# A change to a kernel

A Trainium2 kernel in raw Bass. Each change is traced through the code before it is run; then its result is given, and at the end why.

## The inputs

From the reference program:

~~~python
D_MODEL = 1024
BATCH = 1
SEQ = 256
DEPTH = 1
N_MEM = 256
MIX_WIDTH = D_MODEL
ML_HEADS = 4
ML_WIDTH = MIX_WIDTH // 2
ML_HEAD_DIM = ML_WIDTH // ML_HEADS
ML_CHUNK = 64
ML_CONV = 4
SWA_HEAD_DIM = 64
SWA_WIDTH = MIX_WIDTH - ML_WIDTH
SWA_HEADS = SWA_WIDTH // SWA_HEAD_DIM
SWA_KV_HEADS = SWA_HEADS // 4
SWA_GROUP = SWA_HEADS // SWA_KV_HEADS
SWA_KV_WIDTH = SWA_KV_HEADS * SWA_HEAD_DIM
WINDOW = 128
BLOCK = 128
REL_BUCKETS = 32
REL_MAX_DIST = 128
XA_HEADS = 4
XA_HEAD_DIM = D_MODEL // XA_HEADS
D_FF = 256 * ((8 * D_MODEL // 3 + 255) // 256)
FFN_CONV = 3
ALPHA = (2.0 * DEPTH) ** 0.25
BETA = (8.0 * DEPTH) ** -0.25
EPS = 1e-5
IN_SPLITS = (2 * ML_WIDTH, 3 * ML_WIDTH, 4 * ML_WIDTH, 4 * ML_WIDTH + ML_HEADS, 4 * ML_WIDTH + 2 * ML_HEADS, 4 * ML_WIDTH + 2 * ML_HEADS + SWA_WIDTH, 4 * ML_WIDTH + 2 * ML_HEADS + SWA_WIDTH + SWA_KV_WIDTH)
N_IN = IN_SPLITS[-1] + SWA_KV_WIDTH
f32 = jnp.float32
SC_WIDTH = D_MODEL // 4
SC_GROUPS = 4
SC_KERNEL = 3
def setup_inputs(seed=0):
    out = dict(first_inputs(seed))
    for name, value in second_inputs(seed + 1).items():
        if name != "x":
            out[name + "_2"] = value
    return out
def setup_inputs(seed=0):
    import zlib
    import numpy as np
    out = dict(_drawn_inputs(seed))
    spreads = {}
    factors = {'ml_conv_b': 8.0,
     'ml_i_bias': 42.468,
     'ml_norm_g': 4.99,
     'swa_sinks': 8.0,
     'ffn_conv_b': 5.156,
     'ssm_conv_b_2': 8.0,
     'ssm_d_2': 4.127,
     'ssm_norm_w_2': 5.217}
    for name, (base, spread) in spreads.items():
        noise = np.random.default_rng([zlib.crc32(name.encode()), seed]).standard_normal(out[name].shape)
        drawn = base * np.exp(spread * noise) if base else spread * noise
        out[name] = __import__('jax').numpy.asarray(drawn.astype(out[name].dtype))
    for name, factor in factors.items():
        out[name] = (out[name] * factor).astype(out[name].dtype)
    return out
~~~

## The kernel

This version passes the check below. Parts that the changes do not touch are left out, as marked.

~~~python
from contextlib import ExitStack
import numpy as np
import concourse.bass as bass
from concourse import mybir
F32 = mybir.dt.float32
F32R = mybir.dt.float32r
ALU = mybir.AluOpType
ACT = mybir.ActivationFunctionType
AX = mybir.AxisListType.X
T = 256
ALPHA = 2.0 ** 0.25
LN_EPS = 1e-5
RMS_EPS = 1e-6
BIG = 1e30
HALF = 4
NRAW = 6
NHL = 4
AHEAD = 3
VEC = {}
# ... lines 20 to 34 left out
class Queue:
    def __init__(self, sem):
        self.sem, self.n, self.todo, self.seen = sem, 0, [], {}
    def wait(self, *tokens):
        need = {}
        for t in tokens:
            if t is not None:
                k = id(t[0])
                if t[1] > self.seen.get(k, 0) and t[1] > need.get(k, (None, 0))[1]:
                    need[k] = t
        for k, (sem, v) in need.items():
            self.seen[k] = v
            self.todo.append(lambda e, s=sem, v=v: e.wait_ge(s, v))
    def do(self, fn, *tokens, inc=True):
        self.wait(*tokens)
        if not inc:
            self.todo.append(fn)
            return None
        self.n += 1
        self.todo.append(lambda e: fn(e).then_inc(self.sem, 1))
        return (self.sem, self.n)
    def now(self):
        return (self.sem, self.n)
class Bank:
    def __init__(self, ap):
        self.ap, self.free, self.held = ap, [], False
class Banks:
    def __init__(self, banks):
        self.banks, self.i = banks, 0
    def get(self):
        while True:
            b = self.banks[self.i % len(self.banks)]
            self.i += 1
            if not b.held:
                return b
def build(nc, A, out):
    with ExitStack() as ctx:
        def sb(name, cols, dt=F32):
            return ctx.enter_context(nc.sbuf_tensor(name, [128, cols], dt))
        def sem(name):
            return ctx.enter_context(nc.semaphore(name))
        PE, AC, DV, SP, GP = (Queue(sem(n)) for n in ("s_pe", "s_act", "s_dve", "s_sp", "s_pool"))
        con = sb("con", NC_)
        vec = sb("vec", NV)
        raw = sb("raw", NRAW * 1024)
# ... lines 80 to 89 stand in the diff
        FA = sb("FA", FA_N)
        SMALL = sb("small", 448)
        CB = sb("cb", 1024)
        bk = [Bank(ctx.enter_context(nc.psum_tensor(f"ps{i}", [128, 512], F32))[:, :]) for i in range(8)]
        lin, att = Banks(bk[0:3]), Banks(bk[3:8])
        ROWS = [SQ[:, i // 2, (i % 2) * T:(i % 2 + 1) * T] for i in range(4)] + [st[:, i, :] for i in range(3)]
        at = [0]
        def fa(blocks):
            v = FA[:, at[0] * 256:(at[0] + blocks) * 256]
            at[0] += blocks
            assert at[0] * 256 <= FA_N, at[0]
            return v
        def fat(blocks):
            return fa(blocks).rearrange("p (k t) -> p k t", t=T)
        def C(name, n=128, p=128):
            return con[0:p, CON[name]:CON[name] + n]
        def V(name, i=0, n=1, p=128):
            return vec[0:p, VEC[name] + i:VEC[name] + i + n]
        def act(o, i, f, *w, **kw):
            return AC.do(lambda e: e.activation(o, i, f, **kw), *w)
        def tt(o, a, b, op, *w):
            return DV.do(lambda e: e.tensor_tensor(o, a, b, op), *w)
        def ts(o, a, s1, s2, op0, op1, *w):
            if op1 is None:
                return DV.do(lambda e: e.tensor_scalar(o, a, s1, None, op0), *w)
            return DV.do(lambda e: e.tensor_scalar(o, a, s1, s2, op0, op1), *w)
        def stt(o, a, s, b, op0, op1, *w):
            return DV.do(lambda e: e.scalar_tensor_tensor(out=o, in0=a, scalar=s, in1=b, op0=op0, op1=op1), *w)
        def copy(o, i, *w):
            return DV.do(lambda e: e.tensor_copy(o, i), *w)
        def recip(o, i, *w):
            return DV.do(lambda e: e.reciprocal(o, i), *w)
        def rstd(o, v, eps, *w):
            t = ts(o, v, eps, None, ALU.add, None, *w)
            return t, recip(o, o, act(o, o, ACT.Sqrt, t))
        def mm(o, l, r, *w, start=True, stop=True, inc=False):
            return PE.do(lambda e: e.matmul(o, l, r, start=start, stop=stop, skip_group_check=True), *w, inc=inc)
# ... lines 127 to 129 left out
        def dma(o, i, *w, s=None, q=None):
# ... lines 131 to 134 left out
            q.wait(*w)
            q.todo.append(lambda e: e.dma_start(o, i).then_inc(s, 16))
# ... lines 137 to 139 left out
        t_x = t_xs[-1]
# ... lines 141 to 150 left out
        def add(key, w, c0, kt, mod=0, spread=False):
# ... lines 152 to 158 left out
        def add2(key, w, c0, key1, w1, c1, kt=8, mod=0):
# ... lines 160 to 163 left out
        def add_wide(key, w, c0, kt, mod=0):
            for k0 in range(0, kt, 2):
                part = (slice(0, 128), slice(0, 2), slice(0, 512),
# ... lines 167 to 175 left out
        for c in range(2):
            for k0 in (0, 4):
                parts = [(slice(0, 128), slice(0, 4), slice(128 * g, 128 * g + 128),
# ... lines 179 to 182 left out
        for k0 in (0, 4):
# ... lines 184 to 189 left out
        for c in range(4):
            plan.append(((("wout", c), 0), plain(w_out, 256 * c, 0, 4), 4, True))
            parts = [(slice(64 * g, 64 * g + 64), slice(0, 4), slice(0, 256),
# ... lines 193 to 241 left out
        hfree = [[] for _ in range(NHL)]
# ... lines 243 to 251 left out
        def load():
# ... lines 253 to 258 left out
            for ps, ks, cs, src in plan[i][1] if plan[i][3] is not None else ():
                rval[s] += 16
                dma(rawv(s, plan[i][3])[ps, ks, cs], src, *rfree[s], s=rsem[s])
# ... lines 262 to 265 left out
        t_vec = dma(vec[:, :], A["vecs"])
        t_con = dma(con[:, :], A["consts"])
# ... lines 268 to 274 left out
        def stage(later=False):
# ... lines 276 to 281 left out
            key, _, n, kind = plan[i]
# ... lines 283 to 286 left out
            src = rawv(s, kind)[:, 0:n, :]
            if kind:
                h = nhl[0] % NHL
                nhl[0] += 1
                hi, lo, fr = hlv(hir, h, kind)[:, 0:n, :], hlv(lor, h, kind)[:, 0:n, :], hfree[h]
                assert fr is not None, "its last reader is not issued yet"
                hfree[h] = None
            else:
                h = None
                hi, lo, fr = HIH[:, key[1]:key[1] + n, :], HIL[:, key[1]:key[1] + n, :], []
# ... lines 297 to 326 left out
        def weights(key, k0):
            i = take(key, k0)
            h, a, b = where[i]
            kind = plan[i][3]
            return h, hlv(hir, h, kind), hlv(lor, h, kind), a, b
        class Inp:
            def __init__(self, hi, lo):
                self.hi, self.lo, self.tok, self.free = hi, lo, {}, []
            def put(self, k, n, src, *w):
                a = act(self.hi[:, k:k + n, :], src, ACT.Copy, *w, *self.free)
                b = tt(self.lo[:, k:k + n, :], src, self.hi[:, k:k + n, :].bitcast(F32), ALU.subtract,
                       a, *w, *self.free)
                for j in range(k, k + n):
                    self.tok[j] = (a, b)
                return b
        def three(o, lh, ll, rh, rl, start, stop, low=None):
            mm(o, lh, rh, start=start, stop=False)
            a, b = (ll, rh), (lh, rl)
            mm(o, *a, start=False, stop=False)
            PE.wait(low)
            return PE.do(lambda e: e.matmul(o, *b, start=False, stop=stop, skip_group_check=True), inc=stop)
        def run(g):
            while True:
                try:
                    next(g)
                except StopIteration as e:
                    return e.value
        def linears(keys, kt, x, outs=None):
            return run(linears_g(keys, kt, x, outs))
        def linears_g(keys, kt, x, outs=None):
            bs = [lin.get() for _ in keys]
# ... lines 358 to 361 left out
            done = [None] * len(keys)
            for b in bs:
                PE.wait(*b.free)
            for k0 in range(0, kt, HALF):
                n = min(HALF, kt - k0)
                ws = [weights(key, k0) for key in keys]
                for k in range(n):
                    kk = k0 + k
                    last = kk == kt - 1
                    for c, (h, hi, lo, ta, tb) in enumerate(ws):
                        PE.wait(ta, tb, x.tok[kk][0])
                        if oo[c][0][1] == "t":
                            PE.wait(x.tok[kk][1])
                        for o, kind, *rest in oo[c]:
                            if kind == "f":
                                cv = rest[0]
                                done[c] = three(o, cv(hi, k), cv(lo, k), x.hi[:, kk, :], x.lo[:, kk, :], first[c], last,
                                                x.tok[kk][1])
                            else:
                                tk = slice(rest[0] * 128, rest[0] * 128 + 128)
                                cv = rest[1]
                                done[c] = three(o, x.hi[:, kk, tk], x.lo[:, kk, tk], cv(hi, k), cv(lo, k), first[c], last)
                            first[c] = False
                        if k == n - 1:
                            if not last:
                                fn = PE.todo.pop()
                                hfree[h] = [PE.do(fn)]
                            else:
                                hfree[h] = [done[c]]
                if k0 + HALF < kt:
                    yield
            return list(zip(bs, done))
        def wide_g(key, kt, x):
            bs = [lin.get() for _ in range(2)]
            done = [None] * 2
            for k0 in range(0, kt, 2):
                h, hi, lo, ta, tb = weights(key, k0)
                for k in range(2):
                    kk = k0 + k
                    PE.wait(ta, tb, *x.tok[kk])
                    for m in range(2):
                        if kk == 0:
                            PE.wait(*bs[m].free)
                        tk = slice(m * 128, m * 128 + 128)
                        done[m] = three(bs[m].ap, x.hi[:, kk, tk], x.lo[:, kk, tk], hi[:, k, :], lo[:, k, :], kk == 0, kk == kt - 1)
                hfree[h] = [PE.do(PE.todo.pop()) if done[1] is None else done[1]]
# ... lines 408 to 413 stand in the diff
            r = yield from linears_g([key], kt, x, outs)
            return r[0]
        def wide2(ap):
            return ap.rearrange("p (b t) -> p b t", t=T)
        xin = Inp(INH, INL)
        for t, (k, n) in zip(t_xs, ((0, 2), (2, 2), (4, 4))):
            xin.put(k, n, X[:, k:k + n, :], t)
            if k == 0:
                stage()
        def split(name, *w):
            src, hi, lo = vec[:, VEC[name]:VEC[name] + 64], HIH[:, 20, 0:64], HIL[:, 20, 0:64]
            a = act(hi, src, ACT.Copy, t_vec, *w)
            b = tt(lo, src, hi.bitcast(F32), ALU.subtract, a, *w)
            return (*(v.rearrange("p (k c) -> p k c", c=8) for v in (hi, lo)), (a, b))
        def conv2(o, ps, K, wname, bname, nb, i, *w):
            wv = lambda j, b: V(wname, j * nb + i + b)
            t = [None, None]
            for b in range(2):
                p = ps[:, b * T:(b + 1) * T]
                t[b] = act(o[:, b, :], p, ACT.Identity, *w, scale=wv(K - 1, b), bias=V(bname, i + b))
            t = [t[1], t[1]]
            for s in range(1, K):
                for b in range(2):
                    p = ps[:, b * T:(b + 1) * T]
                    t[b] = stt(o[:, b, s:T], p[:, 0:T - s], wv(K - 1 - s, b), o[:, b, s:T],
# ... lines 439 to 443 left out
        QK = fat(8)
        VM = fa(4).rearrange("p (m c) -> p m c", m=2)
        OG = fat(4)
        SQT = fat(4)
# ... lines 448 to 451 left out
        UC = SMALL[:, 0:8].rearrange("p (m h) -> p m h", m=2)
        def bias_table():
# ... lines 454 to 460 left out
            sv = nc.dram_tensor("toeplitz", [16, 8, 384], F32).ap()
            t = dma(sv.rearrange("r h n -> (r h) n"), gv, t, q=GP)
            ts_ = []
            for i in range(8):
                src = bass.AP(tensor=sv.tensor, offset=127 - 16 * i, ap=[[8 * 384 - 1, 16], [384, 8], [1, 256]])
# ... lines 466 to 471 left out
        wh, wl, tw = split("w_if")
        silu = None
        for c in range(4):
# ... lines 475 to 482 left out
            if c == 1:
                g = lin.get()
                PE.wait(*g.free, *tw)
# ... lines 486 to 507 left out
        mix = Inp(HIH[:, 8:16, :], HIL[:, 8:16, :])
# ... lines 509 to 511 left out
        def projections():
# ... lines 513 to 540 left out
            for c in range(2):
                two = yield from wide_g(("kv", 4 + c), 8, mem)
# ... lines 543 to 551 left out
        PE.wait(t9, t_con, *b.free)
        for m in range(2):
            t = tr(b.ap[:, 4 * m:4 * m + 4], U[:, m * 128:m * 128 + 128], con[0:4, 0:4], inc=(m == 1))
        PE.wait(t_fm)
# ... lines 556 to 560 left out
        b.free = [t_uc, t_em]
# ... lines 562 to 567 left out
        def mlstm(hp):
            AR, EM, DN = ml_arenas[hp]
            fr = t_bi
            h0 = 2 * hp
            bm = att.get()
            PE.wait(*bm.free, t10)
            for h in range(2):
                tm = mm(bm.ap[:, h * T:(h + 1) * T], con[0:4, h0 + h:h0 + h + 1].to_broadcast([4, 128]), Mx, inc=h == 1)
# ... lines 576 to 581 left out
            tw = None
            for h in range(2):
                act(AR[:, h, 0:256], AR[:, h, 0:256], ACT.Exp, a3, t_uc, *fr, scale=-1.0, bias=UC[:, 0, h0 + h:h0 + h + 1])
                tw = act(AR[:, h, 256:384], AR[:, h, 256:384], ACT.Exp, scale=-1.0, bias=UC[:, 1, h0 + h:h0 + h + 1])
            yield 1
            b0, b1 = att.get(), att.get()
            PE.wait(*t_qk.values(), *b0.free)
            for h in range(2):
                t = mm(b0.ap[:, h * T:(h + 1) * T], QK[:, 4 + h0 + h, 0:128], QK[:, h0 + h, :], inc=h == 1)
            PE.wait(*b1.free)
            for h in range(2):
                tb = mm(b1.ap[:, h * 128:(h + 1) * 128], QK[:, 4 + h0 + h, 128:256], QK[:, h0 + h, 128:256], inc=h == 1)
# ... lines 594 to 600 left out
            PE.wait(tS, t_v, *bd.free)
# ... lines 602 to 608 left out
            PE.wait(*bn.free)
            for h in range(2):
                cs = slice((h0 + h) * 128, (h0 + h + 1) * 128)
# ... lines 612 to 629 left out
            tq = act(DN, EM, ACT.Square, tc, td)
            yield 1
            bv = att.get()
            PE.wait(tq, *bv.free)
# ... lines 634 to 647 left out
        def swa(gg, at0, fr, bo):
            at[0] = at0
            LG = fa(6).rearrange("p (j n) -> p j n", j=4)
# ... lines 651 to 655 left out
            PE.wait(*b0.free, got["sq"], got["skv"])
# ... lines 657 to 661 left out
            for jj in range(2):
                b1 = att.get()
                PE.wait(*b1.free)
# ... lines 665 to 670 left out
            ta = DV.do(lambda e: e.tensor_reduce(mx[:, 0, :], LG[:, :, 0:128], AX, ALU.max), tl)
            ta = DV.do(lambda e: e.tensor_reduce(mx[:, 1, :], LG[:, :, 128:384], AX, ALU.max))
# ... lines 673 to 693 left out
            for x in range(3):
                bt = att.get()
                PE.wait(*bt.free, tpr)
                for j in range(4):
                    t = tr(bt.ap[:, j * 128:(j + 1) * 128], LG[:, j, x * 128:(x + 1) * 128], C("ident"), inc=j == 3)
                tpt = act(PT[:, x, :, :], bt.ap.rearrange("p (j q) -> p j q", j=4), ACT.Copy, t, *fr)
                bt.free = [tpt]
            yield 1
            PE.wait(tpt, *bo[0].free, *bo[1].free)
            mm(bo[0].ap[P, :], SVT[:, 0, P], PT[:, 0, :, :])
            mm(bo[1].ap[P, :], SVT[:, 0, P], PT[:, 1, :, :], start=True, stop=False)
            to = mm(bo[1].ap[P, :], SVT[:, 1, P], PT[:, 2, :, :], start=False, stop=True, inc=True)
            got["att", gg] = to
        def swa_end(bo):
            for n in range(2):
                tq = copy(SQT[:, :, n * 128:(n + 1) * 128], bo[n].ap.rearrange("p (j q) -> p j q", j=4), got["att", 0], got["att", 1])
                bo[n].free, bo[n].held = [tq], False
            mix.put(4, 4, SQT, tq)
        def rotate(gens, filler):
            gens = list(gens)
            while gens:
                for g in list(gens):
                    n = next(g, None)
                    if n is None:
                        gens.remove(g)
                    for _ in range(n or 0):
                        next(filler, None)
        fill = projections()
        rotate([mlstm(0), mlstm(1)], fill)
        fr = [PE.now(), DV.now(), AC.now()]
        bo = [att.get(), att.get()]
        for b in bo:
            b.held = True
        rotate([swa(0, tmp0, fr, bo), swa(1, base, fr, bo)], fill)
# ... lines 728 to 736 stand in the diff
        stb = {}
        sumf = [[]]
        XS_SUM = st[:, 0:2, :]
        DG = st[:, 2:4, :].rearrange("p a (m n) -> p a m n", m=2)
        SN = SMALL[:, 424:436]
        o1024 = con[:, CON["o1024"]:CON["o1024"] + 1]
        def preload(fn):
            act(SN[0:1, 11:12], con[0:1, CON["ones"]:CON["ones"] + 1], fn, t_con)
        def part(a, q, i, *w):
            b, n = stb["b"].ap, stb["n"]
            for which, v in ((0, a), (1, q)):
                if v is None:
                    continue
                PE.wait(w[which])
                for m in range(2):
                    col = (2 * which + m) * n + i
                    t = mm(b[:, col:col + 1], v[:, m * 128:(m + 1) * 128], o1024, inc=m == 1)
            return t
# ... lines 755 to 761 stand in the diff
                stb["q"], stb["m"] = q, t
                return q
            if c < 3:
                stb["q"] = tt(SQ[:, 0, :], SQ[:, 0, :], SQ[:, 1, :], ALU.add, q, stb["q"])
                sqf[1] = [stb["q"]]
                if mean:
                    prev = X[:, 0:2, :] if c == 1 else XS_SUM
                    stb["m"] = tt(XS_SUM, prev, src, ALU.add, t, stb["m"], *sumf[0])
                if c == 2:
                    tq = tt(SQ[:, 0, 0:T], SQ[:, 0, 0:T], SQ[:, 0, T:2 * T], ALU.add, stb["q"])
                    tm = tt(st[:, 0, :], st[:, 0, :], st[:, 1, :], ALU.add, stb["m"]) if mean else None
                    def early():
                        open_stats(2)
                        sqf[0] = sumf[0] = [part(st[:, 0, :] if mean else None, SQ[:, 0, 0:T], 0, tm, tq)]
# ... lines 776 to 796 stand in the diff
            if plan[staged[0]:] and plan[staged[0]][3] is True and hfree[nhl[0] % NHL] is not None:
                low = stage(later=True)
            b, n = stb["b"], stb["n"]
            bm = None
            lo = 0 if mean else 2
            a = DV.do(lambda e: e.tensor_reduce(SN[:, lo:4], b.ap[:, lo * n:4 * n].rearrange("p (c i) -> p c i", i=n), AX,
                                                ALU.add), t)
            b.free = [a]
            if mean:
                a = tt(SN[:, 8:10], SN[:, 0:2], SN[:, 0:2], ALU.mult, a)
                a = stt(SN[:, 2:4], SN[:, 2:4], eps, SN[:, 8:10], ALU.add, ALU.subtract, a)
                a = ts(SN[:, 2:4], SN[:, 2:4], eps, None, ALU.max, None, a)
            else:
                a = ts(SN[:, 2:4], SN[:, 2:4], eps, None, ALU.add, None, a)
            q = act(SN[:, 4:6], SN[:, 2:4], ACT.Sqrt, a)
            if mean:
                bm = spread(SN[:, 0:2], 0)
            recip(SN[:, 6:8], SN[:, 4:6], q)
            br = spread(SN[:, 6:8], 1)
            if low:
                low()
            return bm, br
# ... lines 819 to 825 stand in the diff
                k, n = u
                d = dst(k, n)
                for i in range(n):
                    if inp is not None:
                        x = ts(d[:, i, :], d[:, i, :], gcol(k + i), bcol(k + i), ALU.mult, ALU.add, a, t_vec, h)
                    else:
                        x = act(d[:, i, :], d[:, i, :], ACT.Identity, a, t_vec, scale=gcol(k + i), bias=bcol(k + i))
                if inp is None:
                    fin.update({k + i: x for i in range(n)})
                    return x
                x = tt(inp.lo[:, k:k + n, :], d, inp.hi[:, k:k + n, :].bitcast(F32), ALU.subtract, x, h, *inp.free)
                for i in range(n):
                    inp.tok[k + i] = (h, x)
                if dfree is not None:
                    dfree[k // 2 % 2] = [x]
                return x
            for k, n in UNITS:
                d = dst(k, n)
                a = src(k, n)
                fr = dfree[k // 2 % 2] if dfree is not None else []
                if bm is not None:
                    t = tt(d, a, over(bm[0].ap[:, 0:T], n), ALU.subtract, bm[1], *w, *fr)
                    bm[0].free = [t]
                    t = tt(d, d, over(br.ap[:, 0:T], n), ALU.mult, tr_, t)
                else:
                    t = tt(d, a, over(br.ap[:, 0:T], n), ALU.mult, tr_, *w, *(ready[k + i] for i in range(n)), *fr)
                br.free = [t]
                if inp is not None:
                    for i in range(n):
                        h = act(inp.hi[:, k + i, :], d[:, i, :], ACT.Identity, t, t_vec, *inp.free,
                                scale=gcol(k + i), bias=bcol(k + i))
                else:
                    h = square(k, n, d, t)
                if inp is None:
                    held.append(((k, n), t, h))
                    continue
# ... lines 862 to 867 stand in the diff
            for p in held[:3]:
                tail(*p)
            sqp["rest"] = [lambda p=p: tail(*p) for p in held[3:]]
            return fin
        def layer_norm(gn, bn, inp, t, square=None):
# ... lines 873 to 885 stand in the diff
        PY = fa(4).rearrange("p (s m q) -> p s m q", s=2, m=2)
# ... lines 887 to 897 stand in the diff
        def xattn():
            lg = {}
            pr = {}
            pf = [[], []]
            yf = [[], []]
            for i in range(6):
                if i < 4:
                    h = i
                    b = att.get()
                    PE.wait(*b.free, tqc[h], *t_kc)
                    for n in range(2):
                        for d in range(2):
                            t = mm(b.ap[:, n * T:(n + 1) * T], QC[:, 2 * h + d, n * 128:(n + 1) * 128], KC[:, 2 * h + d, :],
                                   start=d == 0, stop=d == 1, inc=(n == 1 and d == 1))
                    mxx, nmx, rsx = (SX[:, 32 * h + 2 * k:32 * h + 2 * k + 2] for k in range(3))
                    t = DV.do(lambda e, b=b, mxx=mxx: e.tensor_reduce(mxx, wide2(b.ap), AX, ALU.max), t, *ph)
                    t = ts(nmx, mxx, -0.0625, None, ALU.mult, None, t)
                    for n in range(2):
                        te = act(PX[:, h % 2, n, :], b.ap[:, n * T:(n + 1) * T], ACT.Exp, t, *pf[h % 2], *ph, scale=0.0625,
                                 bias=nmx[:, n:n + 1], accum_out=rsx[:, n:n + 1])
                    b.free = [te]
                    t = recip(rsx, rsx, te)
                    for n in range(2):
                        t2_ = ts(PX[:, h % 2, n, :], PX[:, h % 2, n, :], rsx[:, n:n + 1], None, ALU.mult, None, t)
                    lg[h] = t2_
                if 1 <= i < 5:
                    h = i - 1
                    b = att.get()
                    PE.wait(*b.free, lg[h])
                    for m in range(2):
                        for n in range(2):
                            t = tr(b.ap[:, m * T + n * 128:m * T + n * 128 + 128], PX[:, h % 2, n, m * 128:m * 128 + 128],
                                   C("ident"), inc=(m == 1 and n == 1))
                    pf[h % 2] = [t]
                    pr[h] = act(PY[:, h % 2, :, :], wide2(b.ap), ACT.Copy, t, *yf[h % 2])
                    b.free = [pr[h]]
                if i >= 2:
                    h = i - 2
                    b = att.get()
                    PE.wait(*b.free, pr[h])
                    for d in range(2):
                        for m in range(2):
                            t = mm(b.ap[:, d * T:(d + 1) * T], VC[:, m, h * 256 + d * 128:h * 256 + d * 128 + 128],
                                   PY[:, h % 2, m, :], start=m == 0, stop=m == 1, inc=(d == 1 and m == 1))
                    yf[h % 2] = [t]
                    t = copy(OCF[:, 2 * h:2 * h + 2, :], wide2(b.ap), t, *ph)
# ... lines 944 to 966 stand in the diff
        def hid_put(c, t):
# ... lines 968 to 982 stand in the diff
            b, t = linear(("down", c), 22, hid)
            t = resid(c, b, t)
            t = stats(c, X[:, 2 * c:2 * c + 2, :], t, True)
        def fold():
            if sqp["fold"]:
                p, h = sqp["fold"]
                if p == 0:
                    open_stats(4)
                v = SQ[:, p % 2, 0:T]
                t = tt(v, v, SQ[:, p % 2, T:2 * T], ALU.add, h)
                sqp["t"] = part(None, v, p, None, t)
                sqf[p % 2] = [sqp["t"]]
                sqp["fold"] = None
        sqp = {"fold": None}
        def square3(k, n, d, t):
            b = k // 2 % 2
            s_ = SQ[:, b, (k % 2) * T:(k % 2 + n) * T].rearrange("p (b t) -> p b t", t=T)
            for i in range(n):
                h = act(s_[:, i, :], d[:, i, :], ACT.Square, t, *sqf[b], scale=V("ln3_g", k + i), bias=V("ln3_b", k + i))
            if k % 2 or n == 2:
                fold()
                sqp["fold"] = k // 2, h
            return h
        t_x3 = layer_norm("ln3_g", "ln3_b", None, t, square3)
        at[0] = 0
        ph = [PE.now(), DV.now(), AC.now()]
        def mod_bias(a, b):
            return tt(MOD[:, a:b], MOD[:, a:b], V("mod_b", a, b - a), ALU.add, DV.now())
        t_gm = stt(GM[:, 0:8], MOD[:, 8:16], 1.0, V("g_pre_mix", n=8), ALU.add, ALU.mult, mod_bias(0, 16))
        HB = fat(4)
        hb_free = [[], []]
        def pre_norm(gi, si, inp, t):
            _, br = finish(False, RMS_EPS, t)
            for fn in sqp.pop("rest", ()):
# ... lines 1017 to 1020 left out
        h1.free = [PE.now()]
        pre_norm(0, 0, h1, sqp["t"])
        at[0] = base2 = 0
        Z = fat(4)
# ... lines 1025 to 1031 left out
        def ev(name, dst, func=None, got=None):
# ... lines 1033 to 1039 left out
        wh, wl, tw = split("w_dt", PE.now())
        two = linears([("q", 2), ("k", 2)], 8, h1)
# ... lines 1042 to 1044 left out
        PE.wait(*bdt.free, *tw)
# ... lines 1046 to 1050 left out
        b.free = [t_v2]
        dt, aa, ee, uu, ac, nac, one = (v[0:8, :] for v in ROWS)
        def dt_chain():
# ... lines 1054 to 1057 left out
            ta = ts(uu, ee, 1.0, None, ALU.add, None, t)
            yield
            tl = act(aa, uu, ACT.Ln, ta)
            tb = stt(ee, uu, -1.0, ee, ALU.add, ALU.subtract, ta)
# ... lines 1062 to 1075 left out
            PE.wait(*b.free, t_nac, t_dt)
# ... lines 1077 to 1087 left out
        for i, (n, dst) in enumerate((("xs0", XS[:, 0:2, :]), ("xs1", XS[:, 2:4, :]), ("bc", BCT))):
# ... lines 1089 to 1101 left out
        b.free = [t]
# ... lines 1103 to 1105 left out
        b.free = [t]
# ... lines 1107 to 1116 left out
        b.free = [t]
# ... lines 1118 to 1122 left out
        GLS = fat(16)
        t_gl = {}
        t_br = {}
        def gates():
            def gate(c):
                b, t = yield from linear_g(("gl", c), 8, h1)
                dst = GLS[:, 2 * c:2 * c + 2, :] if c < 8 else GLC[:, 2 * c - 16:2 * c - 14, :]
# ... lines 1130 to 1132 left out
            def branch(key, c, x, g):
                b, t = yield from linear_g((key, c), 2, x)
                dst = GLS[:, 2 * g:2 * g + 2, :]
# ... lines 1136 to 1150 left out
        ZT = fa(3).rearrange("p (h n) -> p h n", h=2)
        LK = fa(3).rearrange("p (h n) -> p h n", h=2)
        LM = fa(3).rearrange("p (h n) -> p h n", h=2)
        GLC = fat(8)
        def sbreak():
            fr = []
            ms = C("mstrict").unsqueeze(1).to_broadcast([128, 2, 128])
            for hp in range(2):
                b0 = [att.get(), att.get()]
                for h in range(2):
                    P = slice(64 * h, 64 * h + 64)
                    PE.wait(*b0[h].free, t_q2, t_k2)
# ... lines 1163 to 1166 left out
                ta = act(LK, ZT, ACT.Abs, tz, *fr)
# ... lines 1168 to 1176 left out
                br, bs = att.get(), att.get()
                r3 = wide2(br.ap)
                PE.wait(*br.free, tlm)
# ... lines 1180 to 1192 left out
                PE.wait(*bo.free, t, t_v2)
                for h in range(2):
                    P = slice(64 * h, 64 * h + 64)
                    cs = slice(hp * 128 + 64 * h, hp * 128 + 64 * h + 64)
# ... lines 1197 to 1201 left out
                fr = [t]
# ... lines 1203 to 1206 left out
        def ssm_values():
            for m in range(2):
                b = att.get()
                PE.wait(*b.free, *t_xs)
# ... lines 1211 to 1217 left out
        def ssm_scores(gi, *w):
            P = slice(64 * gi, 64 * gi + 64)
            b = att.get()
            PE.wait(*b.free)
# ... lines 1222 to 1225 left out
        def ssm_pair(gi, hp, AR, n, *w):
            h0 = 4 * gi + 2 * hp
            b = att.get()
            PE.wait(*b.free, t_ac)
# ... lines 1230 to 1242 left out
            PE.wait(*bo.free, t, got["xd"])
            for h in range(2):
                P2_ = slice(64 * h, 64 * h + 64)
                cs = slice((h0 + h) * 64, (h0 + h) * 64 + 64)
# ... lines 1247 to 1254 left out
        def ssm_norm(gi):
            y2 = XS[:, 2 * gi:2 * gi + 2, :]
            tq = act(Z[:, 2 * gi:2 * gi + 2, :], y2, ACT.Square, got["pair", gi, 0][0], got["pair", gi, 1][0])
            yield 2
            b = att.get()
            PE.wait(*b.free, tq)
# ... lines 1261 to 1280 left out
        for _ in fill:
# ... lines 1282 to 1284 left out
        for c in range(4):
            SGC = GLC[:, 2 * c:2 * c + 2, :]
# ... lines 1287 to 1292 left out
            done = (2 * c, 2, SGC, t)
# ... lines 1294 to 1297 left out
        def post(key, kt, inp, gi, waits, last):
            two = linears([(key, 0), (key, 1)], kt, inp) if kt == 8 else []
            for c in range(4):
                b, t = two[c] if c < len(two) else linear((key, c), kt, inp)
                ts_ = stats(c, wide2(b.ap), t, False)
                for i in range(2):
                    k = 2 * c + i
                    tm_ = act(MO[:, k, :], b.ap[:, i * T:(i + 1) * T], ACT.Copy, t, t_gm, *waits, scale=GM[:, gi + k:gi + k + 1])
# ... lines 1306 to 1308 left out
            for c in range(4):
# ... lines 1310 to 1312 left out
                xc = X[:, 2 * c:2 * c + 2, :]
# ... lines 1314 to 1328 left out
        h2.free = [PE.now()]
# ... lines 1330 to 1336 left out
        gfree = [[DV.now(), AC.now()] for _ in range(NG)]
        hd = Inp(HIH, HIL)
        hd.free = [PE.now()]
        two = linears([("fi", 0), ("fi", 11)], 8, h2)
# ... lines 1341 to 1354 left out
        SP.wait(*o)
# ... lines 1356 to 1358 left out
        def _(e):
# ... lines 1360 to 1362 left out
        def _(e):
# ... lines 1364 to 1366 left out
        def _(e):
# ... lines 1368 to 1370 left out
        def _(e):
# ... lines 1372 to 1374 left out
        def _(e):
# ... lines 1376 to 1443 left out
~~~

## The check

Each version is built for the chip and then run in the instruction-level simulator with its race detector on. The run must end, and the outputs must be finite and agree with the reference within bounds. A version can fail by a data race, a semaphore race, a deadlock, NaN or inf, wrong values, a read of memory that it has not written, or a refusal by the build. The simulator fills memory that was never written with NaN and refuses most reads of bytes that still belong to an earlier tile.

## Change 1, to the kernel above

~~~diff
--- before.py
+++ after.py
@@ -80,10 +80,13 @@
         hir = sb("hir", NHL * 1024, F32R)
         lor = sb("lor", NHL * 1024, F32R)
         X = sb("X", 2048)[:, :].rearrange("p (k t) -> p k t", t=T)
-        INH = sb("INH", 2048, F32R)[:, :].rearrange("p (k t) -> p k t", t=T)
-        INL = sb("INL", 2048, F32R)[:, :].rearrange("p (k t) -> p k t", t=T)
-        HIH = sb("HIH", 22 * T, F32R)[:, :].rearrange("p (k t) -> p k t", t=T)
-        HIL = sb("HIL", 22 * T, F32R)[:, :].rearrange("p (k t) -> p k t", t=T)
+        TE = T + 4
+        INHX = sb("INH", 8 * TE, F32R)[:, :].rearrange("p (k t) -> p k t", t=TE)
+        INLX = sb("INL", 8 * TE, F32R)[:, :].rearrange("p (k t) -> p k t", t=TE)
+        INH, INL = INHX[:, :, 0:T], INLX[:, :, 0:T]
+        HIHF, HILF = sb("HIH", 22 * T, F32R), sb("HIL", 22 * T, F32R)
+        HIH = HIHF[:, :].rearrange("p (k t) -> p k t", t=T)
+        HIL = HILF[:, :].rearrange("p (k t) -> p k t", t=T)
         SQ = sb("SQ", 1024)[:, :].rearrange("p (a n) -> p a n", a=2)
         st = sb("st", 4 * T)[:, :].rearrange("p (a t) -> p a t", t=T)
         FA_N = 60 * 256
@@ -408,6 +411,40 @@
                 if k0 + 2 < kt:
                     yield
             return list(zip(bs, done))
+        class Late(Inp):
+            def __init__(self, hi, lo, n):
+                super().__init__(hi, lo)
+                self.n, self.ext = n, []
+            def put_scaled(self, k, src, g, *w):
+                a = act(self.hi[:, k, 0:T], src, ACT.Copy, *w, *self.free, scale=g)
+                self.tok[k] = (a, stt(self.lo[:, k, 0:T], src, g, self.hi[:, k, 0:T].bitcast(F32), ALU.mult, ALU.subtract,
+                                      a, *w, *self.free))
+            def vector(self, i, src, *w):
+                h = self.hi[:, :, T + i:T + i + src.shape[2]]
+                a = act(h, src, ACT.Copy, *w, *self.free)
+                b = tt(self.lo[:, :, T + i:T + i + src.shape[2]], src, h.bitcast(F32), ALU.subtract, a, *w, *self.free)
+                self.ext = [a, b]
+        def late_g(keys, x):
+            bs = [(lin.get(), att.get()) for _ in keys]
+            done = [None] * len(keys)
+            PE.wait(*x.ext)
+            for k0 in (0, HALF):
+                ws = [weights(key, k0) for key in keys]
+                for k in range(HALF):
+                    kk = k0 + k
+                    for c, (h, hi, lo, ta, tb) in enumerate(ws):
+                        PE.wait(ta, tb, x.tok[kk][0])
+                        for j, b in enumerate(bs[c]):
+                            if kk == 0:
+                                PE.wait(*b.free)
+                            cs = slice(128 * j, 128 * j + 128)
+                            done[c] = three(b.ap[:, 0:T + x.n], hi[:, k, cs], lo[:, k, cs], x.hi[:, kk, 0:T + x.n],
+                                            x.lo[:, kk, 0:T + x.n], kk == 0, kk == 7, x.tok[kk][1])
+                        if k == HALF - 1:
+                            hfree[h] = [done[c] if kk == 7 else PE.do(PE.todo.pop())]
+                    if kk < 7:
+                        yield
+            return list(zip(bs, done))
         def linear(key, kt, x, outs=None):
             return linears([key], kt, x, outs)[0]
         def linear_g(key, kt, x, outs=None):
@@ -728,9 +765,9 @@
         swa_end(bo)
         for _ in fill:
             pass
-        def resid(c, b, t, alpha=ALPHA):
+        def resid(c, b, t, *w):
             xc = X[:, 2 * c:2 * c + 2, :]
-            t = stt(xc, xc, alpha, wide2(b.ap), ALU.mult, ALU.add, t, t_x)
+            t = stt(xc, xc, ALPHA, wide2(b.ap), ALU.mult, ALU.add, t, *w)
             b.free = [t]
             return t
         sqf = [[], []]
@@ -755,7 +792,7 @@
         def open_stats(n):
             stb["b"], stb["n"] = att.get(), n
             PE.wait(t_con, *stb["b"].free)
-        def stats(c, src, t, mean):
+        def stats(c, src, t, mean, defer=False):
             sq = SQ[:, int(c > 0), :].rearrange("p (b t) -> p b t", t=T)
             q = act(sq, src, ACT.Square, t, *sqf[int(c > 0)])
             if c == 0:
@@ -776,21 +813,76 @@
                     stb["early"] = early
                     preload(ACT.Sqrt)
                 return tq if c == 2 else stb["q"]
-            stb["early"]()
             tm = tt(st[:, 1, :], src[:, 0, :], src[:, 1, :], ALU.add, t) if mean else None
             tq = tt(SQ[:, 1, 0:T], SQ[:, 1, 0:T], SQ[:, 1, T:2 * T], ALU.add, q)
-            t = part(st[:, 1, :] if mean else None, SQ[:, 1, 0:T], 1, tm, tq)
-            sqf[1] = [t]
-            sumf[0] = [t]
-            return t
-        def spread(v, i):
-            dg = DG[:, i, :, :]
-            t = tt(dg, C("ident").unsqueeze(1).to_broadcast([128, 2, 128]), v.unsqueeze(2).to_broadcast([128, 2, 128]),
-                   ALU.mult, DV.now(), t_con, *dgf[i])
-            b = att.get()
-            t = mm(b.ap[:, 0:T], C("ones"), dg.rearrange("p m n -> p (m n)"), t, *b.free, inc=True)
+            def parts():
+                stb["early"]()
+                t = part(st[:, 1, :] if mean else None, SQ[:, 1, 0:T], 1, tm, tq)
+                sqf[1] = [t]
+                sumf[0] = [t]
+                return t
+            return parts if defer else parts()
+        def diag(v, i):
+            return tt(DG[:, i, :, :], C("ident").unsqueeze(1).to_broadcast([128, 2, 128]),
+                      v.unsqueeze(2).to_broadcast([128, 2, 128]), ALU.mult, DV.now(), t_con, *dgf[i])
+        def spread(v, i, t=None, b=None):
+            t = t or diag(v, i)
+            b = b or att.get()
+            t = mm(b.ap[:, 0:T], C("ones"), DG[:, i, :, :].rearrange("p m n -> p (m n)"), t, *b.free, inc=True)
             dgf[i] = [t]
             return b, t
+        def moments(t):
+            b, n = stb["b"], stb["n"]
+            a = DV.do(lambda e: e.tensor_reduce(SN[:, 0:4], b.ap[:, 0:4 * n].rearrange("p (c i) -> p c i", i=n), AX, ALU.add), t)
+            b.free = [a]
+            a = tt(SN[:, 8:10], SN[:, 0:2], SN[:, 0:2], ALU.mult, a)
+            a = stt(SN[:, 2:4], SN[:, 2:4], LN_EPS, SN[:, 8:10], ALU.add, ALU.subtract, a)
+            a = ts(SN[:, 2:4], SN[:, 2:4], LN_EPS, None, ALU.max, None, a)
+            q = act(SN[:, 4:6], SN[:, 2:4], ACT.Sqrt, a)
+            tm = diag(SN[:, 0:2], 0)
+            recip(SN[:, 6:8], SN[:, 4:6], q)
+            return tm, diag(SN[:, 6:8], 1)
+        MB, RB = st[:, 0, :], st[:, 1, :]
+        def rows_out(ts_):
+            b = att.get()
+            fr = b.free
+            PE.wait(*fr)
+            rows = []
+            for i, row in enumerate((MB, RB)):
+                o = b.ap[:, i * T:(i + 1) * T]
+                t = mm(o, C("ones"), DG[:, i, :, :].rearrange("p m n -> p (m n)"), ts_[i], inc=True)
+                dgf[i] = [t]
+                rows.append(t)
+            t = act(st[:, 0:2, :], wide2(b.ap), ACT.Copy, rows[1])
+            b.free = [t]
+            return tuple((Bank(row), t) for row in (MB, RB))
+        def late_ln(g, parts, early=None):
+            n, t, tok, rows = 0, None, None, None
+            while True:
+                try:
+                    next(g)
+                except StopIteration as e:
+                    return e.value, rows
+                n += 1
+                if n == 2:
+                    tok = moments(parts())
+                if n == 5:
+                    rows = rows_out(tok)
+                    if early:
+                        early(rows)
+        def centre(i, unit, n, dst, ts_, *w):
+            bs, t = unit
+            vs = [SMALL[:, 328 + 6 * i + 3 * j:331 + 6 * i + 3 * j] for j in range(2)]
+            for j, b in enumerate(bs):
+                a = copy(vs[j][:, 0:n], b.ap[:, T:T + n], t)
+                a = stt(dst[:, j, :], MB, vs[j][:, 0:1], b.ap[:, 0:T], ALU.mult, ALU.subtract, a, *ts_, *w)
+                b.free = [a]
+            return vs, tt(dst, dst, over(RB, 2), ALU.mult, a)
+        def normal(i, unit, dst, ts_, *w):
+            vs, a = centre(i, unit, 2, dst, ts_, *w)
+            for j in range(2):
+                t = act(dst[:, j, :], dst[:, j, :], ACT.Identity, a, scale=-1.0, bias=vs[j][:, 1:2])
+            return t
         dgf = [[], []]
         def finish(mean, eps, t):
             low = None
@@ -819,7 +911,9 @@
         UNITS = ((0, 1), (1, 1), (2, 2), (4, 2), (6, 2))
         def over(ap, n):
             return ap.unsqueeze(1).to_broadcast([128, n, T])
-        def apply(bm, br, src, dst, gcol, bcol, inp, *w, dfree=None, square=None, ready=None):
+        def apply(*a, **kw):
+            return run(apply_g(*a, **kw))
+        def apply_g(bm, br, src, dst, gcol, bcol, inp, *w, dfree=None, square=None, ready=None):
             br, tr_ = br
             pend, held, fin = None, [], {}
             def tail(u, a, h):
@@ -862,6 +956,7 @@
                 if pend:
                     tail(*pend)
                 pend = ((k, n), t, h)
+                yield
             if inp is not None:
                 return tail(*pend)
             fold()
@@ -873,13 +968,21 @@
             bm, br = finish(True, LN_EPS, t)
             xs = lambda k, n: X[:, k:k + n, :]
             return apply(bm, br, xs, xs, lambda k: V(gn, k), lambda k: V(bn, k), inp, square=square)
-        for c in range(4):
-            b, t = linear(("wout", c), 8, mix)
-            t = resid(c, b, t)
-            t = stats(c, X[:, 2 * c:2 * c + 2, :], t, True)
-        x1 = Inp(INH, INL)
-        x1.free = [PE.now()]
-        layer_norm("ln1_g", "ln1_b", x1, t)
+        def vec3(name):
+            return V(name, n=8).unsqueeze(2)
+        def norm_in(key, kt, inp, xg, gcol, tw, *w):
+            for c in range(4):
+                b, t = linear((key, c), kt, inp)
+                t = resid(c, b, t, *w[c])
+                parts = stats(c, X[:, 2 * c:2 * c + 2, :], t, True, defer=True)
+                for k in (2 * c, 2 * c + 1):
+                    xg.put_scaled(k, X[:, k, :], gcol(k), t, tw)
+            return parts
+        xg = Late(INHX, INLX, 2)
+        xg.free = [PE.now()]
+        xg.vector(0, vec3("ln1_g"), t_vec)
+        xg.vector(1, vec3("ln1_b"), t_vec)
+        parts = norm_in("wout", 8, mix, xg, lambda k: V("ln1_g", k), t_vec, *[[t_x]] * 4)
         at[0] = base
         QC = fat(8)
         PX = fa(4).rearrange("p (s n m) -> p s n m", s=2, n=2)
@@ -887,11 +990,21 @@
         SX = SMALL[:, 40:168]
         ph = [PE.now(), DV.now(), AC.now()]
         tqc = []
-        two = linears([("xq", 0), ("xq", 1)], 8, x1)
+        two, rows = late_ln(late_g([("xq", 0), ("xq", 1)], xg), parts)
+        t_rows = [rows[0][1], rows[1][1]]
+        t_x1 = []
+        def x_update():
+            c = len(t_x1)
+            xc = X[:, 2 * c:2 * c + 2, :]
+            t = tt(xc, xc, over(MB, 2), ALU.subtract, *t_rows)
+            t = tt(xc, xc, over(RB, 2), ALU.mult, t)
+            t_x1.append([act(X[:, k, :], X[:, k, :], ACT.Identity, t, scale=V("ln1_g", k), bias=V("ln1_b", k))
+                         for k in (2 * c, 2 * c + 1)])
         for c in range(4):
-            b, t = two[c] if c < 2 else linear(("xq", c), 8, x1)
-            tqc.append(copy(QC[:, 2 * c:2 * c + 2, :], wide2(b.ap), t, *ph))
-            b.free = [tqc[-1]]
+            u = two[c] if c < 2 else run(late_g([("xq", c)], xg))[0]
+            tqc.append(normal(c, u, QC[:, 2 * c:2 * c + 2, :], t_rows, *ph))
+            if c in (1, 2):
+                x_update()
         oc = Inp(INH, INL)
         oc.free = [PE.now()]
         OCF = fat(8)
@@ -944,23 +1057,37 @@
                     b.free = [t]
                     oc.put(2 * h, 2, OCF[:, 2 * h:2 * h + 2, :], t)
                 yield
-        for _ in xattn():
-            pass
-        for c in range(4):
-            b, t = linear(("xo", c), 8, oc)
-            t = resid(c, b, t)
-            t = stats(c, X[:, 2 * c:2 * c + 2, :], t, True)
+        xg = Late(*(v[:, 0:8 * (T + 2)].rearrange("p (k t) -> p k t", t=T + 2) for v in (HIHF, HILF)), 2)
+        xg.free = [PE.now()]
+        for i, _ in enumerate(xattn()):
+            if i in (3, 4):
+                x_update()
+        xg.vector(0, vec3("ln2_g"))
+        xg.vector(1, vec3("ln2_b"))
+        parts = norm_in("xo", 8, oc, xg, lambda k: V("ln2_g", k), t_vec, *t_x1)
         x2 = Inp(INH, INL)
         x2.free = [PE.now()]
-        layer_norm("ln2_g", "ln2_b", x2, t)
         at[0] = base
         NG = 3
         GA = [fat(2) for _ in range(NG)]
         GB = [fat(2) for _ in range(NG)]
         gfree = [[PE.now(), DV.now(), AC.now()] for _ in range(NG)]
         hid = Inp(HIH, HIL)
+        xs = lambda k, n: X[:, k:k + n, :]
+        ln2 = []
+        def ln2_start(rows):
+            ln2.append(apply_g(*rows, xs, xs, lambda k: V("ln2_g", k), lambda k: V("ln2_b", k), x2))
+            for _ in range(3):
+                next(ln2[0])
+        two, rows = late_ln(late_g([("up", 0), ("up", 11)], xg), parts, ln2_start)
         hid.free = [PE.now()]
-        two = linears([("up", 0), ("up", 11)], 8, x2)
+        t_rows = [rows[0][1], rows[1][1]]
+        t_up = []
+        for u, dst in zip(two, (GA[1], GB[1])):
+            t_up.append(normal(len(t_up), u, dst, t_rows, *gfree[1]))
+            next(ln2[0], None)
+        for _ in ln2[0]:
+            pass
         late = None
         def hid_mul(c, tgl, tc):
             return c, tt(GA[c % NG], GA[c % NG], GB[c % NG], ALU.mult, tgl, *tc)
@@ -968,15 +1095,17 @@
             gfree[c % NG] = [hid.put(2 * c, 2, GA[c % NG], t)]
         for c in range(11):
             s = c % NG
-            b, t = linear(("up", c), 8, x2) if c else two[0]
+            b, t = linear(("up", c), 8, x2) if c else (Bank(GA[1].rearrange("p b t -> p (b t)")), t_up[0])
             m = hid_mul(*late) if late else None
             tc = conv2(GA[s], b.ap, 3, "ffn_conv_w", "ffn_conv_b", 44, 2 * c, t, *gfree[s])
             b.free = tc
             if m:
                 hid_put(*m)
-            b, t = linear(("up", 11 + c), 8, x2) if c else two[1]
+            b, t = linear(("up", 11 + c), 8, x2) if c else (Bank(GB[1].rearrange("p b t -> p (b t)")), t_up[1])
             tc2 = conv2(GB[s], b.ap, 3, "ffn_conv_w", "ffn_conv_b", 44, 22 + 2 * c, t, *gfree[s])
             b.free = tc2
+            if c == 0:
+                gfree[1] = [*tc, *tc2]
             late = (c, act(GA[s], GA[s], ACT.Gelu_apprx_tanh, *tc), tc2)
         hid_put(*hid_mul(*late))
         for c in range(4):
~~~

### Trace

1. The diff in order, without judgement.
   - `INH`/`INL` become 256-column views of 260-stride buffers. `HIHF`/`HILF` keep 22*T columns under the old views.
   - `Late` (`put_scaled`, `vector`) and `late_g` add 258-column matmuls, taking one `lin` and one `att` bank per key.
   - `resid` drops `alpha` and the fixed `t_x`, and takes waits instead.
   - `stats` can defer its statistics matmuls. `spread` is split into `diag` plus matmul.
   - `moments`, `rows_out`, `late_ln`, `centre`, `normal` are new. They touch `SN`, `DG`, `st[:, 0:2]` and `SMALL[:, 328:352]`.
   - `apply` becomes a generator. LN1 and LN2 become late norms feeding `xq` and `up`. `x_update` rewrites `X` later.
   - The first `up` pair lands in `GA[1]`/`GB[1]`, and `conv2` reads it from there.

2. Algebra. With xg = g∘x, columns 0..255 give W'(g∘x), column 256 gives W'g and column 257 gives W'b. `stt(dst, MB, vs[j][:, 0:1], b.ap[:, 0:T], ALU.mult, ALU.subtract)` gives m·W'g − W'(g∘x). Multiplying by `RB` and applying `scale=-1.0, bias=vs[j][:, 1:2]` gives r(W'gx − m·W'g) + W'b. This equals the projection of the layer norm, so the signs are right.

3. Are all 258 moving columns written before the read? `put_scaled` writes 0:T for k = 0..7, and the two `vector` calls write T and T+1 for all eight k. `h` has shape [128,8,1] and so has `vec3`. In the first buffer columns 258 and 259 of each stride are unwritten, but the read stops at `T + x.n` = 258. In the second the stride is 258 and every column is covered. `self.ext` keeps only the second pair of tokens; each is the later count on its own queue (ACT and DVE are strict FIFO by the Trainium skill's TensorE page), and `PE.wait(*x.ext)` precedes the first matmul. 258 fp32 columns fit one 512-column bank.

4. Buffer reuse. The second `xg` takes 8*258 = 2064 columns of `HIHF`, 16 past block 7 and into `mix`. `xg.free = [PE.now()]` is taken after `wout` and all `xq` matmuls, so `mix` readers are covered. `hid.free` is reset after `late_ln`, when the last `up` matmul has an increment. `oc.free` follows the last `xq` matmul, and `x2.free` follows `xo`. All four windows are ordered.

5. `late_g` loop and weight slots. For k0 = 0, two weights are taken. At kk = 3, `hfree[h]` gets `PE.do(PE.todo.pop())`; the popped entry is the third matmul of j = 1, a bare function since `inc=stop` is False. At kk = 7 it gets `done[c]`, the j = 1 token. No other weight consumer runs at a yield, because `ln2_start` only emits vector and ACT work. Both slots are released before the k0 = 4 request. `stage`'s assertion is therefore met as in `linears_g`; the inside of `take` is left out.

6. Yields. `yield` fires after kk = 0..6, seven times. At n = 2 `moments(parts())` runs; at n = 5 `rows_out(tok)` runs. Both are reached, so `rows` is set. Every token waited on belongs to an instruction already appended, so no cycle can arise among the queues.

7. Banks. For `xq`: `att` gives A, B to the pair, C to `open_stats` inside `parts`, D to `rows_out`, E to `xq` 2, and A again to `xq` 3. `lin` goes L0, L1, L2, L0. Does A get reused before evacuation? `normal(0, ...)` is issued before, and `centre` sets `b.free = [a]` after its last PSUM read; the `kk == 0` wait uses it. `rows_out` writes two halves of D; the second start clears written-bits, but the first half is already complete and does not accumulate, so its data stays.

8. `st` lifetime. `parts` reads `st[:, 0]` and `st[:, 1]` on PE. `tm` in `stats` is now issued before `early`'s matmul, but it writes row 1 while `early` reads row 0. `rows_out`'s ACT write waits `rows[1]`, a later PE increment than those reads. `DG` is rows 2:4, disjoint. The next writer of rows 0:2 is the `xo` `stats`; it waits the `resid` token on DVE, after every `centre` and `x_update` read on that queue.

9. `moments`: the reduction covers 4*2 columns, exactly those `part` fills with n = 2. `diag` waits `DV.now()`, so the first sees the mean and the second sees `recip`. `recip` waits `q`. `SN` columns 0..9 are written before use.

10. In-place rewrite of `X`. ACT reads `X` in `put_scaled` and in the squares. `x_update` waits `t_rows`, an ACT token later than those reads, and its DVE predecessors are covered through the chain diag → PE → ACT. Counts: called at c = 1, 2 and at i = 3, 4 of six yields, giving four entries; `*t_x1` gives `w[0..3]`, and `resid` waits them. `t_rows` is rebound only after all four calls. The LN2 `apply_g` similarly waits `bm[1]` first.

11. `apply_g` arguments: `*rows` fills `bm` and `br` as (Bank, token) pairs; `x2` is `inp`. Five units: three `next` in `ln2_start`, two after the `normal` calls, then the drain loop runs the last `tail`. `x2.tok[0..7]` exists before `linear(("up", 1), ...)`. Other callers go through `run`, which returns the value.

12. `GA[1]` as a source. `normal` waits `gfree[1]` (after `xo`), and `conv2(GA[0], ...)` waits `t_up`. Could `conv2` at c = 1 overwrite `GA[1]` early? `gfree[1] = [*tc, *tc2]` is passed to it. The return line of `conv2` is left out, but `tc` already served as the PSUM bank's release.

13. `SMALL[:, 328:352]` for `vs`: clear of `SX` 40:168 and `SN` 424:436. Other holders of those columns are left out. The `up` phase rewrites i = 0, 1; ACT's earlier bias read precedes through `tqc`, the attention and `xo`. `vs` is read by `stt` after the copy's token.

14. Operand legality. `centre` has one PSUM input per instruction, which meets the one-PSUM-input rule of the Trainium skill's PSUM page. `stt` and ACT `Copy` with a per-partition scale are forms already in use. All starts are on partition 0. Growth is 2*8*4*4 = 256 bytes per partition; the total cannot be formed with the sizes of `con` and `vec` left out. Hidden uses of `INH` as a contiguous row cannot be judged.

15. Weighing: no printed line yields a fault. The riskiest access is the ACT write of `st[:, 0:2]` over statistics still being read, closed by `act(st[:, 0:2, :], wide2(b.ap), ACT.Copy, rows[1])`. Next is the reuse of `GA[1]`, closed by `gfree[1] = [*tc, *tc2]`. The forecast is a pass, with residual risk in the left-out holders of `SMALL` and `INH`.

Verdict before the run: it passes the check (chance of passing: 77 in 100).

### Result

The version passed the check. It also gave the right result on a Trainium2 chip.

## Why change 1 passed

A near version failed with a data race:

~~~text
PsumBankConflict: PSUM bank conflict (core 0): Activation READ(ps6) and the earlier PE WRITE(ps6) both use PSUM bank 6, partitions 0-31, and nothing orders them: the earlier instruction is PE instruction #1199 and engine Activation is only synchronized with PE instructions through #1198.
Prior Instruction I-2276 :  PE Matmult wait:S[s_dve]>=222 out=[dt.float32@ps6_set+256:[[512, 128], [1, 256]]] in=[dt.float32@st_set+768:[[1024, 128], [1, 256]], dt.float32@con_set+512:[[897, 128], [1, 128]]] start_tensor_calc=True stop_tensor_calc=True tile_size=(128, 128) tile_position=(0, 0)  update:S[s_pe]++1
[cut]
~~~

From that version to this one:

~~~diff
--- before.py
+++ after.py
@@ -854,7 +854,7 @@
                 dgf[i] = [t]
                 rows.append(t)
-            rows = [act(row, b.ap[:, i * T:(i + 1) * T], ACT.Copy, rows[i]) for i, row in enumerate((MB, RB))]
-            b.free = [rows[1]]
-            return tuple((Bank(row), t) for row, t in zip((MB, RB), rows))
+            t = act(st[:, 0:2, :], wide2(b.ap), ACT.Copy, rows[1])
+            b.free = [t]
+            return tuple((Bank(row), t) for row in (MB, RB))
         def late_ln(g, parts, early=None):
             n, t, tok, rows = 0, None, None, None
~~~

`rows_out` puts two broadcast matmuls into one bank, columns 0 to 255 and 256 to 511, and then evacuates both halves. The risk is the order of that evacuation. The passing line, `t = act(st[:, 0:2, :], wide2(b.ap), ACT.Copy, rows[1])`, waits for the second matmul, so no PE write to the bank can still be running when ScalarE reads it.

The near version copied each half on its own token, `rows[i]`. Its message names I-2276, PE instruction #1199, writing `ps6_set+256` from `st_set+768`. That is the second matmul, whose operand is `DG[:, 1, :, :]`. Activation was synchronized only through #1198, so the reader is the copy of the first half, which waits on `rows[0]`; the copy of the second half waits on `rows[1]`, the second matmul's own token. The columns are disjoint, but the bank and partitions 0-31 are shared.

The rule is in the Trainium skill's PSUM page and in the message: two engines may not touch one bank and quadrant at once, whatever the columns, so waits must follow the bank. TensorE's matmuls complete in program order, so `rows[1]` covers both writes. `b.free = [t]` then protects the bank's next user. The version passed the simulator and gave the right result on a chip; the near version on a chip is not run.

The trace in hindsight. The forecast was right. Step 15 named the deciding line, `act(st[:, 0:2, :], wide2(b.ap), ACT.Copy, rows[1])`, but only as guarding statistics in `st` that are still being read. Step 7 looked at the two halves of the bank and closed only on the written-bits; neither asked whether ScalarE may read one half while PE writes the other, which is what the near version broke. Step 5 rested on the left-out inside of `take`, step 12 on the left-out return of `conv2`, and steps 13 and 14 on left-out holders of `SMALL`, users of `INH` and sizes. The pass settles these for this build, and the chip run shows the result right.

To carry over. When several matmuls share a PSUM bank and another engine evacuates it in parts, check that every part is ordered against every matmul into that bank and quadrant, not only against the one that wrote its own columns.
